# RWKV-7 chunk recurrence: evacuation of the eighth power, the early input products and the diagonal decay blocks rescheduled across the Vector, Scalar and Tensor engines

A Trainium2 kernel in raw Bass, reviewed for correctness before it was run.

## The reference

~~~python
import math
import jax, jax.numpy as jnp
from jax import lax
import numpy as np
D_MODEL = 1024
BATCH = 1
SEQ = 512
DEPTH = 2
CHUNK = 64
N_META = 16
D_FF = 2816
N_BRANCH = 3
BRANCH_W = 512
RW_HEADS = 8
RW_HEAD = 64
RW_LORA_W = 64
RW_LORA_A = 64
RW_LORA_G = 128
RW_COLS = 3 * BRANCH_W + RW_LORA_W + RW_LORA_A + RW_LORA_G
RW_GN_EPS = 64e-5
ML_HEADS = 4
ML_HEAD = 128
ML_CONV = 4
ML_CHUNK = 64
ML_COLS = 4 * BRANCH_W + 2 * ML_HEADS
DSA_HEADS = 8
DSA_HEAD = 64
DSA_LATENT = 128
IDX_HEADS = 8
IDX_HEAD = 64
TOPK_MAX = 256
QBLOCK = 128
DSA_COLS = BRANCH_W + DSA_LATENT + IDX_HEADS * IDX_HEAD + IDX_HEAD + IDX_HEADS
GATE_COLS = N_BRANCH * D_MODEL
N_IN = RW_COLS + ML_COLS + DSA_COLS + GATE_COLS
NORM_EPS = 1e-6
kernel_name = "hybrid_rwkv7_mlstm_dsa_macaron_encoder"
def _split(x, sizes):
    return jnp.split(x, np.cumsum(sizes)[:-1].tolist(), axis=-1)
def _chunk_ids(t_len):
    pos = jnp.arange(t_len)
    return jnp.where(pos < N_META, 0, 1 + (pos - N_META) // CHUNK)
def _rms_norm(x, g):
    xf = x.astype(jnp.float32)
    y = xf * lax.rsqrt(jnp.mean(xf * xf, axis=-1, keepdims=True) + NORM_EPS)
    return (y * g.astype(jnp.float32)).astype(x.dtype)
def _swiglu(x, w_in, w_out):
    gate, up = jnp.split(x @ w_in, 2, axis=-1)
    return (jax.nn.silu(gate) * up) @ w_out
def _causal_dwconv(x, w, b):
    k_w, c = w.shape
    y = lax.conv_general_dilated(x, w[:, None, :].astype(x.dtype), window_strides=(1,),
                                 padding=[(k_w - 1, 0)], dimension_numbers=("NWC", "WIO", "NWC"),
                                 feature_group_count=c)
    return y + b
def _rwkv7_scan(r, w, k, v, kh, a):
    b, _, h, n = r.shape
    def step(s, xs):
        r_t, w_t, k_t, v_t, kh_t, a_t = xs
        sk = jnp.einsum("bhvk,bhk->bhv", s, kh_t)
        s = (s * w_t[:, :, None, :] - sk[..., None] * (a_t * kh_t)[:, :, None, :]
             + v_t[..., None] * k_t[:, :, None, :])
        return s, jnp.einsum("bhvk,bhk->bhv", s, r_t)
    xs = tuple(jnp.moveaxis(t, 1, 0) for t in (r, w, k, v, kh, a))
    _, y = lax.scan(step, jnp.zeros((b, h, n, n), jnp.float32), xs)
    return jnp.moveaxis(y, 0, 1)
def _rwkv7_mixer(p, mu, w0, w_up, a0, a_up, g_up, k_k, k_a, r_k, gn_gain, gn_bias):
    bsz, t_len, _ = p.shape
    f32 = jnp.float32
    prev = jnp.pad(p, ((0, 0), (1, 0), (0, 0)))[:, :-1]
    p = p + (prev - p) * mu
    r, k, v, w_lo, a_lo, g_lo = _split(p, (BRANCH_W, BRANCH_W, BRANCH_W, RW_LORA_W, RW_LORA_A, RW_LORA_G))
    d = (w0 + jnp.tanh(w_lo) @ w_up).astype(f32)
    decay = jnp.exp(-math.exp(-0.5) * jax.nn.sigmoid(d))
    a = jax.nn.sigmoid(a0 + a_lo @ a_up)
    gate = jax.nn.sigmoid(g_lo) @ g_up
    def heads(t):
        return t.astype(f32).reshape(bsz, t_len, RW_HEADS, RW_HEAD)
    kappa = heads(k * k_k)
    kh = kappa / jnp.maximum(jnp.sqrt(jnp.sum(kappa * kappa, axis=-1, keepdims=True)), 1e-12)
    k = k * (1.0 + (a - 1.0) * k_a)
    r_h, k_h, v_h, a_h = heads(r), heads(k), heads(v), heads(a)
    w_h = decay.reshape(bsz, t_len, RW_HEADS, RW_HEAD)
    y = _rwkv7_scan(r_h, w_h, k_h, v_h, kh, a_h)
    mean = jnp.mean(y, axis=-1, keepdims=True)
    var = jnp.mean((y - mean) ** 2, axis=-1, keepdims=True)
    y = (y - mean) * lax.rsqrt(var + RW_GN_EPS)
    y = y * gn_gain.astype(f32).reshape(RW_HEADS, RW_HEAD) + gn_bias.astype(f32).reshape(RW_HEADS, RW_HEAD)
    y = y + jnp.sum(r_h * k_h * r_k.astype(f32), axis=-1, keepdims=True) * v_h
    return (y.reshape(bsz, t_len, BRANCH_W) * gate.astype(f32)).astype(p.dtype)
def _mlstm_mixer(p, conv_w, conv_b, i_bias, f_bias, norm_gain):
    bsz, t_len, _ = p.shape
    f32 = jnp.float32
    qk, v, o, ig, fg = _split(p, (2 * BRANCH_W, BRANCH_W, BRANCH_W, ML_HEADS, ML_HEADS))
    qk = jax.nn.silu(_causal_dwconv(qk, conv_w, conv_b))
    q, k = jnp.split(qk, 2, axis=-1)
    nc = -(-t_len // ML_CHUNK)
    pad = nc * ML_CHUNK - t_len
    def to_chunks(t):
        t = jnp.pad(t.astype(f32), [(0, 0), (0, pad)] + [(0, 0)] * (t.ndim - 2))
        t = t.reshape((bsz, nc, ML_CHUNK) + t.shape[2:])
        return jnp.transpose(t, (1, 0, 3, 2) + tuple(range(4, t.ndim)))
    hd = (bsz, t_len, ML_HEADS, ML_HEAD)
    q_c = to_chunks(q.reshape(hd))
    k_c = to_chunks(k.reshape(hd)) * ML_HEAD ** -0.5
    v_c = to_chunks(v.reshape(hd))
    ig_c = to_chunks(ig + i_bias)
    lf_c = jax.nn.log_sigmoid(to_chunks(fg + f_bias))
    tril = jnp.tril(jnp.ones((ML_CHUNK, ML_CHUNK), bool))
    def step(carry, xs):
        c_st, n_st, m_st = carry
        q_t, k_t, v_t, i_t, lf_t = xs
        b = jnp.cumsum(lf_t, axis=-1)
        g_tot = b[..., -1]
        log_d = jnp.where(tril, b[..., :, None] - b[..., None, :] + i_t[..., None, :], -jnp.inf)
        m_j = jnp.maximum(b + m_st[..., None], jnp.max(log_d, axis=-1))
        s = jnp.einsum("bhjd,bhsd->bhjs", q_t, k_t) * jnp.exp(log_d - m_j[..., None])
        inter = jnp.exp(b + m_st[..., None] - m_j)
        num = jnp.einsum("bhjs,bhsd->bhjd", s, v_t) + inter[..., None] * jnp.einsum("bhvk,bhjk->bhjv", c_st, q_t)
        den = jnp.sum(s, axis=-1) + inter * jnp.einsum("bhk,bhjk->bhj", n_st, q_t)
        h = num / jnp.maximum(jnp.abs(den), jnp.exp(-m_j))[..., None]
        w_log = g_tot[..., None] - b + i_t
        m_new = jnp.maximum(g_tot + m_st, jnp.max(w_log, axis=-1))
        wgt = jnp.exp(w_log - m_new[..., None])
        dec = jnp.exp(g_tot + m_st - m_new)
        c_st = dec[..., None, None] * c_st + jnp.einsum("bhsv,bhsk->bhvk", wgt[..., None] * v_t, k_t)
        n_st = dec[..., None] * n_st + jnp.einsum("bhs,bhsk->bhk", wgt, k_t)
        return (c_st, n_st, m_new), h
    init = (jnp.zeros((bsz, ML_HEADS, ML_HEAD, ML_HEAD), f32),
            jnp.zeros((bsz, ML_HEADS, ML_HEAD), f32),
            jnp.zeros((bsz, ML_HEADS), f32))
    _, h = lax.scan(step, init, (q_c, k_c, v_c, ig_c, lf_c))
    h = jnp.transpose(h, (1, 0, 3, 2, 4)).reshape(bsz, nc * ML_CHUNK, ML_HEADS, ML_HEAD)[:, :t_len]
    h = h * lax.rsqrt(jnp.mean(h * h, axis=-1, keepdims=True) + NORM_EPS)
    h = h.reshape(bsz, t_len, BRANCH_W) * norm_gain.astype(f32)
    return (jax.nn.sigmoid(o.astype(f32)) * h).astype(p.dtype)
def _dsa_mixer(p, kv_norm, w_uk, w_uv, top_k):
    bsz, t_len, _ = p.shape
    f32 = jnp.float32
    q, c_kv, q_idx, k_idx, w_idx = _split(p, (BRANCH_W, DSA_LATENT, IDX_HEADS * IDX_HEAD, IDX_HEAD, IDX_HEADS))
    c_kv = _rms_norm(c_kv, kv_norm)
    q = q.reshape(bsz, t_len, DSA_HEADS, DSA_HEAD)
    q_lat = jnp.einsum("bthd,hdc->bthc", q, w_uk) * DSA_HEAD ** -0.5
    q_idx = q_idx.reshape(bsz, t_len, IDX_HEADS, IDX_HEAD)
    w_idx = w_idx * (IDX_HEADS * IDX_HEAD) ** -0.5
    cid = _chunk_ids(t_len)
    nb = -(-t_len // QBLOCK)
    pad = nb * QBLOCK - t_len
    def blocks(t):
        t = jnp.pad(t, [(0, 0), (0, pad)] + [(0, 0)] * (t.ndim - 2))
        return jnp.moveaxis(t.reshape((bsz, nb, QBLOCK) + t.shape[2:]), 1, 0)
    q_cid = jnp.pad(cid, (0, pad), mode="edge").reshape(nb, QBLOCK)
    def attend(args):
        ql, qi, wi, qc = args
        s = jnp.einsum("bqhd,bkd->bqhk", qi, k_idx)
        score = jnp.einsum("bqhk,bqh->bqk", jax.nn.relu(s), wi).astype(f32)
        allowed = cid[None, :] <= qc[:, None]
        score = jnp.where(allowed[None], score, -jnp.inf)
        top_s, top_i = lax.top_k(score, top_k)
        valid = jnp.isfinite(top_s)
        kv = jax.vmap(lambda c, i: c[i])(c_kv, top_i)
        logits = jnp.einsum("bqhc,bqkc->bqhk", ql, kv).astype(f32)
        logits = jnp.where(valid[:, :, None, :], logits, -jnp.inf)
        prob = jax.nn.softmax(logits, axis=-1).astype(kv.dtype)
        return jnp.einsum("bqhk,bqkc->bqhc", prob, kv)
    o = lax.map(attend, (blocks(q_lat), blocks(q_idx), blocks(w_idx), q_cid))
    o = jnp.moveaxis(o, 0, 1).reshape(bsz, nb * QBLOCK, DSA_HEADS, DSA_LATENT)[:, :t_len]
    y = jnp.einsum("bthc,hcd->bthd", o, w_uv)
    return y.reshape(bsz, t_len, BRANCH_W)
def setup_inputs(seed: int = 0) -> dict:
    key = jax.random.key(seed)
    ks = iter(jax.random.split(key, 32))
    f32 = jnp.float32
    def nrm(shape, scale):
        return jax.random.normal(next(ks), shape, f32) * scale
    return {
        "x": nrm((BATCH, SEQ, D_MODEL), 1.0),
        "meta_tokens": nrm((N_META, D_MODEL), 1.0),
        "norm_gain": 1.0 + nrm((DEPTH, 6, D_MODEL), 0.02),
        "ffn_w_in": nrm((DEPTH, 2, D_MODEL, 2 * D_FF), D_MODEL ** -0.5),
        "ffn_w_out": nrm((DEPTH, 2, D_FF, D_MODEL), D_FF ** -0.5),
        "w_in": nrm((DEPTH, D_MODEL, N_IN), D_MODEL ** -0.5),
        "rw_mu": jax.random.uniform(next(ks), (DEPTH, RW_COLS), f32),
        "rw_w0": jnp.linspace(-6.5, -1.5, BRANCH_W, dtype=f32) + nrm((DEPTH, BRANCH_W), 0.1),
        "rw_w_up": nrm((DEPTH, RW_LORA_W, BRANCH_W), RW_LORA_W ** -0.5),
        "rw_a0": nrm((DEPTH, BRANCH_W), 0.1),
        "rw_a_up": nrm((DEPTH, RW_LORA_A, BRANCH_W), RW_LORA_A ** -0.5),
        "rw_g_up": nrm((DEPTH, RW_LORA_G, BRANCH_W), RW_LORA_G ** -0.5),
        "rw_k_k": 0.85 + nrm((DEPTH, BRANCH_W), 0.02),
        "rw_k_a": 1.0 + nrm((DEPTH, BRANCH_W), 0.02),
        "rw_r_k": nrm((DEPTH, RW_HEADS, RW_HEAD), 0.1),
        "rw_gn_gain": 1.0 + nrm((DEPTH, BRANCH_W), 0.02),
        "rw_gn_bias": nrm((DEPTH, BRANCH_W), 0.02),
        "ml_conv_w": nrm((DEPTH, ML_CONV, 2 * BRANCH_W), ML_CONV ** -0.5),
        "ml_conv_b": nrm((DEPTH, 2 * BRANCH_W), 0.02),
        "ml_i_bias": nrm((DEPTH, ML_HEADS), 0.1),
        "ml_f_bias": jnp.linspace(3.0, 6.0, ML_HEADS, dtype=f32) + nrm((DEPTH, ML_HEADS), 0.1),
        "ml_norm_gain": 1.0 + nrm((DEPTH, BRANCH_W), 0.02),
        "dsa_kv_norm": 1.0 + nrm((DEPTH, DSA_LATENT), 0.02),
        "dsa_w_uk": nrm((DEPTH, DSA_HEADS, DSA_HEAD, DSA_LATENT), DSA_HEAD ** -0.5),
        "dsa_w_uv": nrm((DEPTH, DSA_HEADS, DSA_LATENT, DSA_HEAD), DSA_LATENT ** -0.5),
        "w_branch": nrm((DEPTH, N_BRANCH, BRANCH_W, D_MODEL), BRANCH_W ** -0.5),
        "w_out": nrm((DEPTH, D_MODEL, D_MODEL), D_MODEL ** -0.5),
    }
def reference(x, meta_tokens, norm_gain, ffn_w_in, ffn_w_out, w_in, rw_mu, rw_w0, rw_w_up, rw_a0,
              rw_a_up, rw_g_up, rw_k_k, rw_k_a, rw_r_k, rw_gn_gain, rw_gn_bias, ml_conv_w, ml_conv_b,
              ml_i_bias, ml_f_bias, ml_norm_gain, dsa_kv_norm, dsa_w_uk, dsa_w_uv, w_branch, w_out):
    bsz, seq, d = x.shape
    top_k = min(TOPK_MAX, seq // 4)
    h = jnp.concatenate([jnp.broadcast_to(meta_tokens.astype(x.dtype)[None], (bsz, N_META, d)), x], axis=1)
    t_len = seq + N_META
    for l in range(DEPTH):
        g = norm_gain[l]
        h = h + 0.5 * _rms_norm(_swiglu(_rms_norm(h, g[0]), ffn_w_in[l, 0], ffn_w_out[l, 0]), g[1])
        u = _rms_norm(h, g[2])
        p_rw, p_ml, p_dsa, p_gate = _split(u @ w_in[l], (RW_COLS, ML_COLS, DSA_COLS, GATE_COLS))
        y_rw = _rwkv7_mixer(p_rw, rw_mu[l], rw_w0[l], rw_w_up[l], rw_a0[l], rw_a_up[l], rw_g_up[l],
                            rw_k_k[l], rw_k_a[l], rw_r_k[l], rw_gn_gain[l], rw_gn_bias[l])
        y_ml = _mlstm_mixer(p_ml, ml_conv_w[l], ml_conv_b[l], ml_i_bias[l], ml_f_bias[l], ml_norm_gain[l])
        y_dsa = _dsa_mixer(p_dsa, dsa_kv_norm[l], dsa_w_uk[l], dsa_w_uv[l], top_k)
        branches = jnp.stack([y_rw, y_ml, y_dsa], axis=2)
        proj = jnp.einsum("btgc,gcd->btgd", branches, w_branch[l])
        gates = jax.nn.sigmoid(p_gate.reshape(bsz, t_len, N_BRANCH, d))
        mixed = jnp.sum(gates * proj, axis=2) @ w_out[l]
        h = h + _rms_norm(mixed, g[3])
        h = h + 0.5 * _rms_norm(_swiglu(_rms_norm(h, g[4]), ffn_w_in[l, 1], ffn_w_out[l, 1]), g[5])
    return h[:, N_META:]
_drawn_inputs = setup_inputs
def setup_inputs(seed=0):
    import zlib
    import numpy as np
    out = dict(_drawn_inputs(seed))
    spreads = {}
    factors = {'rw_k_k': 3.073,
     'rw_gn_gain': 2.938,
     'ml_conv_b': 2.812,
     'ml_i_bias': 64.0,
     'ml_norm_gain': 2.836,
     'dsa_kv_norm': 3.766}
    for name, (base, spread) in spreads.items():
        noise = np.random.default_rng([zlib.crc32(name.encode()), seed]).standard_normal(out[name].shape)
        drawn = base * np.exp(spread * noise) if base else spread * noise
        out[name] = __import__('jax').numpy.asarray(drawn.astype(out[name].dtype))
    for name, factor in factors.items():
        out[name] = (out[name] * factor).astype(out[name].dtype)
    return out
~~~

## The kernel before

This version passed the check below.

Parts that the change does not touch are left out, as marked.

~~~python
import math
from contextlib import ExitStack
import numpy as np
import concourse.bass as bass
from concourse import mybir
F32 = mybir.dt.float32
F32R = mybir.dt.float32r
ALU = mybir.AluOpType
ACT = mybir.ActivationFunctionType
AX = mybir.AxisListType.X
ds = bass.ds
P = 128
D_MODEL, SEQ, N_META, DEPTH, D_FF = 1024, 512, 16, 2, 2816
T = SEQ + N_META
H2 = T // 2
KD = D_MODEL // P
KF = D_FF // P
BW = 512
RW_COLS, ML_COLS = 1792, 2056
C_IG = RW_COLS + 2048
C_DSA = RW_COLS + ML_COLS
C_KIDX = C_DSA + BW + P + 512
C_GATE = C_KIDX + 64 + 8
N_IN = C_GATE + 3 * D_MODEL
EPS = 1e-6
GN_EPS = 64e-5
CH = 16
GC = 3
NC = T // CH
NG = T // (CH * GC)
TOPK = 128
FILL, TAKEN, NEG = -3.0e38, -3.3e38, -1.0e30
DECAY = -math.exp(-0.5)
G_NORM, G_CONVW, G_CONVB, G_MU, G_W0, G_A0, G_KK, G_KA, G_RK, G_GG, G_GB, G_MLN, G_KVN = (
    0, 48, 80, 88, 102, 106, 110, 114, 118, 122, 126, 130, 134)
G_END = 135
T_R, T_K, T_V, T_WA, T_G = 0, 4, 8, 12, 13
T_MQ, T_MK, T_MV, T_MO = 14, 18, 22, 26
T_DQ, T_CKV, T_QI = 30, 34, 35
NPROJ = 39
QT = [(0, N_META)] + [(N_META + P * j, P) for j in range(SEQ // P)]
ST_ = [(s, min(P, T - s)) for s in range(0, T, P)]
# ... lines 43 to 56 left out
def build_program(nc, x, meta_tokens, norm_gain, ffn_w_in, ffn_w_out, w_in, rw_mu, rw_w0, rw_w_up,
# ... lines 58 to 61 left out
    with ctx:
        sems, names, named, signals = [], {}, {}, []
        def sem(name):
            s = ctx.enter_context(nc.semaphore(name))
# ... lines 66 to 73 left out
        def sb(stack, name, shape, dt=F32, side="left"):
            names[name] = names.get(name, 0) + 1
            return stack.enter_context(nc.sbuf_tensor(f"{name}_{names[name]}", shape, dt, side=side))
        PS = ctx.enter_context(nc.psum_tensor("PS", [P, 8, 512], F32))
# ... lines 78 to 229 left out
        class Lead:
# ... lines 231 to 283 left out
            def tensor_post(self, pe):
                self.column_sums(ssq[:, 2], True, False)
                self.column_sums(ssq[:, 1], False, True).then_inc(S("summed"), 1)
                self.occupy(pe, 4)
                self.spread_out(pe, 0)
# ... lines 289 to 307 left out
            def vector(self, v):
# ... lines 309 to 329 left out
                if self.later:
                    own(nc.vector.tensor_scalar(halves(rs[:]), self.wide_sums, 1.0 / D_MODEL, EPS, ALU.mult, ALU.add))
                    v.sem_inc(S("sums_read"), 1)
                    nc.vector.reciprocal(rs[:], rs[:]).then_inc(S("recip"), 1)
                    return
# ... lines 335 to 349 left out
        def phase_post_norm(st):
            lead = Lead(st, None, None, (4, 6, 0), False)
            with nc.Block() as block:
                @block.scalar
# ... lines 354 to 385 left out
        def phase_ffn(hh, hl, l, which, pre, gain):
            with ExitStack() as st:
                R = 4
                W, WH, WL = (sb(st, n, [P, R, 4, P], dt) for n, dt in (("W", F32), ("W_high", F32R), ("W_low", F32R)))
# ... lines 390 to 393 left out
                NI = KF // 2
                NIN = 2 * 2 * KF
                PARTS = tuple((k0, min(4, KF - k0)) for k0 in range(0, KF, 4))
                NOUT = len(PARTS) * KD
# ... lines 398 to 401 left out
                with nc.Block() as block:
                    @block.sync
                    def _(sp):
                        def load(n, r, src):
                            sp.wait_ge(S("split"), n + 1)
                            sp.sem_inc(S("asked"), 1)
                            sp.dma_start(W[:, r, 0:src.shape[1]], src).then_inc(landed[r], 16)
                        sp.sem_inc(S("split"), R)
                        for n, (t, k0) in enumerate(first):
                            load(n, n % R, wi[:, k0:k0 + 4, t // 2 * P + t % 2 * D_FF:t // 2 * P + t % 2 * D_FF + P])
# ... lines 412 to 422 left out
                    def _(g):
                        def low(n, r, nk):
                            g.wait_ge(S("high"), n + 1)
                            g.sem_inc(S("pool_passed"), 1)
                            g.tensor_tensor(WL[:, r, 0:nk], W[:, r, 0:nk], WH[:, r, 0:nk].bitcast(F32), ALU.subtract
                                            ).then_inc(S("split"), 1)
# ... lines 429 to 434 left out
                    def _(pe):
# ... lines 436 to 442 left out
                        def tile(i, s):
                            pe.wait_ge(dve_evac, 4 * i + s + 1)
                            for q in range(2):
                                pe.wait_ge(S("split"), 8 * i + 2 * s + q + 1 + R)
                                for j in range(4):
                                    product(s, (2 * s + q) % R, j, 4 * q + j)
                        pe.sem_inc(S("unit_done"), R)
                        lead.tensor_post(pe)
                        for k in range(KD):
# ... lines 452 to 457 left out
                            lead.tensor_square(pe, k)
                        pe.sem_inc(dve_evac, 4)
                        pe.wait_ge(S("sums_read"), 1)
                        tile(0, 2)
# ... lines 462 to 488 left out
                    def _(act):
                        def high(n, turn, r, nk):
                            act.wait_ge(landed[r], 16 * turn + 16)
                            act.wait_ge(S("unit_done"), n + 1)
                            act.sem_inc(S("act_passed"), 1)
                            nc.scalar.activation(WH[:, r, 0:nk], W[:, r, 0:nk], ACT.Copy).then_inc(S("high"), 1)
                        def silu(i, j):
# ... lines 496 to 520 left out
                    def _(v):
# ... lines 522 to 524 left out
                        with v.Fori(0, NI) as i:
                            for j in range(2):
# ... lines 527 to 530 left out
                                v.wait_ge(S("gate_out"), 2 * i + j + 1)
                                v.sem_inc(dve_evac, 1)
                                v.wait_ge(S("unit_done"), 8 * i + 4 * j + 4 + R)
                                nc.vector.tensor_tensor(halves(hid[:, j]), ps(1), halves(rs[:]), ALU.mult
# ... lines 535 to 552 left out
        def phase_merge(gates, y_of, mh, ml, l, gain, st):
            R = 4
            W, WH, WL = (sb(st, n, [P, R, 4, P], dt) for n, dt in (("W", F32), ("W_high", F32R), ("W_low", F32R)))
# ... lines 556 to 567 left out
            NU = len(units)
# ... lines 569 to 571 left out
            NG = 2 * KD
            done = S("unit_done")
            out = Out(st, gain, 1.0, done)
            with nc.Block() as block:
# ... lines 576 to 658 left out
                def _(v):
                    own = Chain(v, dve_own)
                    tt = nc.vector.tensor_tensor
                    def y_low(s):
                        for k in range(4):
                            v.wait_ge(S("y_high"), 4 * s + k + 1)
                            tt(yl[:, k], y_of[s][:, k], yh[:, k].bitcast(F32), ALU.subtract).then_inc(S("y_low"), 1)
                    y_low(0)
                    out.gains(v)
                    for m in range(KD):
                        v.wait_ge(done, at_unit["b", 0, m, 0] + 1)
                        v.wait_ge(S("first_gate"), m + 1)
                        tt(halves(gates[:, m]), branch_ps(m), halves(gates[:, m]), ALU.mult).then_inc(S("multiplied"), 1)
                    for s in (1, 2):
                        y_low(s)
                        for m in range(KD):
# ... lines 675 to 677 left out
                            v.wait_ge(act_evac, n + 1)
                            tt(halves(part[:, q % 2]), branch_ps(q), halves(gt[:, n % 4]), ALU.mult
                               ).then_inc(S("multiplied"), 1)
                            v.wait_ge(S("multiplied"), q + 1)
                            own(tt(x, x, part[:, q % 2], ALU.add))
                            if s == 2:
                                own(nc.vector.tensor_copy(mh[:, m], x))
                                tt(ml[:, m], x, mh[:, m].bitcast(F32), ALU.subtract).then_inc(S("mixture"), 1)
                    out.add(v)
        def phase_end(st):
# ... lines 688 to 713 left out
        def phase_rwkv(pj, pj_dsa, tok, y_of, l, st):
# ... lines 715 to 742 left out
            RAW = 4
            lead = Lead(early, [s4[:, i] for i in range(4)], G_NORM + 2 * KD, (0, 2, 1), False)
            ORDER = (T_WA,) + tuple(range(T_K, T_K + 4)) + (T_G,) + tuple(range(T_R, T_R + 4)) + tuple(
                range(T_V, T_V + 4))
# ... lines 747 to 762 left out
            with nc.Block() as block:
# ... lines 764 to 782 left out
                def _(v):
# ... lines 784 to 789 left out
                    def mix(i):
                        t = ORDER[i]
                        v.wait_ge(S("d_out"), i + 1)
                        own(nc.vector.scalar_tensor_tensor(
                            out=pj[:, t, 1:T], in0=raw[:, i % RAW, 0:T - 1], scalar=col(G_MU, t), in1=pj[:, t, 1:T],
                            op0=ALU.mult, op1=ALU.add))
                        v.sem_inc(S("mixed"), 1)
                    mix(0)
                    for m in range(4):
# ... lines 799 to 815 left out
                    for m in range(4):
                        mix(10 + m)
                        v.wait_ge(S("kappa_spread"), m + 1)
                        own(nc.vector.tensor_tensor(halves(kh[:, m]), halves(kh[:, m]), spread2(m), ALU.mult))
                        v.sem_inc(S("kappa_scaled"), 1)
                    v.wait_ge(S("sigmoid"), 8)
                    for m in range(4):
# ... lines 823 to 829 left out
                    own(nc.vector.tensor_tensor(p_c, by_chunk(kh), by_chunk(s1[:]), ALU.mult))
                    v.sem_inc(S("kh_used"), 1)
                    own(nc.vector.tensor_tensor(r_, r_, s2[:], ALU.mult))
                    ends = by_chunk(s2[:])[:, :, :, CH - 1:CH].broadcast_to([P, NC, 4, CH])
# ... lines 834 to 841 left out
                def _(act):
# ... lines 843 to 850 left out
                    act.wait_ge(S("omm"), 1)
                    lead.scalar(act, lambda act, k: dense.after(act, 0 if k is None else 4, False)
                                if k in (None, 5) else None)
                    dense.after(act, 8, False)
                    dense.after(act, 12, False)
                    dense.after(act, 16)
                    act.wait_ge(S("mixed"), 1)
# ... lines 858 to 951 left out
            sg = sb(rec, "sg", [P, 2, GC, 5, 64])
            tk = sb(rec, "tk", [P, 2, GC, 3, 64])
            rr = sb(rec, "rr", [P, GC, P])
            bm, vm, um, mm, nn = (sb(rec, n, [P, GC, 4, 64]) for n in ("bm", "vm", "um", "mm", "nn"))
            n2, n4 = (sb(rec, n, [P, GC, 2, 64]) for n in ("n2", "n4"))
            n8, za, zb, qp = (sb(rec, n, [P, GC, 64]) for n in ("n8", "za", "zb", "qp"))
            xx = sb(rec, "xx", [P, GC, 2, 64])
            state = sb(rec, "state", [P, 4, 64])
            V, BT, CT = range(3)
            X_P, X_V = range(2)
            PAR = (slice(0, 64), slice(64, P))
            gw = GC * CH
            tps = PS[:, 3:5].rearrange("p a b -> p (a b)")[:, 0:768].rearrange("p (c k n) -> p c k n", c=GC, k=4)
            nps = PS[:, 5, 0:GC * P].rearrange("p (c k n) -> p c k n", c=GC, k=2)
            solved = PS[:, 5, 0:GC * P].rearrange("p (c k n) -> p c k n", c=GC, k=2)
            wps = PS[:, 0, 0:GC * 64].rearrange("p (c n) -> p c n", c=GC)
            zps = PS[:, 1, 256:256 + GC * 64].rearrange("p (c n) -> p c n", c=GC)
            sps = PS[:, 6, 0:256].rearrange("p (a n) -> p a n", a=4)
            yps = PS[:, 7, 0:GC * 64].rearrange("p (c n) -> p c n", c=GC)
            n_ps = (PS[:, 3, 0:256], PS[:, 3, 256:512], PS[:, 4, 0:256])
            flat = lambda t: t.rearrange("p a n -> p (a n)")
            def tokens(t, g, c):
                t0 = g * gw + c * CH
                return t[:, :, t0:t0 + CH]
            with nc.Block() as block:
                @block.vector
                def _(v):
                    own = Chain(v, dve_own)
                    tt = nc.vector.tensor_tensor
                    def add_inputs(p, c):
                        v.wait_ge(S("stepped"), GC * p + c + 1)
                        if c == 0:
                            v.wait_ge(S("inputs_out"), p + 1)
                        tt(state[:], sps, nn[:, c], ALU.add).then_inc(S("state"), 1)
                    nc.vector.memset(state[:], 0.0).then_inc(S("state"), 1)
                    for g in range(NG):
                        s = g % 2
                        if g:
                            add_inputs(g - 1, 0)
                        v.wait_ge(S("products"), g + 1)
                        tt(sg[:, s].rearrange("p c k n -> p c (k n)"), PS[:, 0:GC, 0:320],
                           flat(causal[:]).unsqueeze(1).broadcast_to([P, GC, 320]), ALU.mult
                           ).then_inc(S("masked"), 1)
                        v.wait_ge(S("masked"), g + 1)
                        own(tt(za[:], sg[:, s, :, 0], eye2[:].unsqueeze(1).broadcast_to([P, GC, 64]), ALU.add))
                        if g:
                            add_inputs(g - 1, 1)
                        v.wait_ge(S("squared"), 3 * g + 1)
                        own(nc.vector.tensor_copy(n2[:], nps))
                        v.sem_inc(S("powers"), 1)
                        v.wait_ge(S("squared"), 3 * g + 2)
                        nc.vector.tensor_copy(n4[:], nps)
                        own(tt(zb[:], zps, za[:], ALU.add))
                        v.sem_inc(S("powers"), 1)
                        if g:
                            add_inputs(g - 1, 2)
                        for c in range(GC):
                            w = s2[:, :, g * gw + (c + 1) * CH - 1:g * gw + (c + 1) * CH]
                            tt(mm[:, c], eye2[:].unsqueeze(1).broadcast_to([P, 4, 64]),
                               w.broadcast_to([P, 4, 64]), ALU.mult)
                        v.wait_ge(S("squared"), 3 * g + 3)
                        nc.vector.tensor_copy(n8[:], nps[:, :, 0])
                        own(tt(za[:], zps, zb[:], ALU.add))
                        v.sem_inc(S("powers"), 1)
                        v.wait_ge(S("last_factor"), g + 1)
                        tt(zb[:], zps, za[:], ALU.add).then_inc(S("inverse"), 1)
                        v.wait_ge(S("solution"), g + 1)
                        tt(um[:], xx[:, :, X_V].unsqueeze(2).broadcast_to([P, GC, 4, 64]),
                           pairmask[:].unsqueeze(1).broadcast_to([P, GC, 4, 64]), ALU.mult
                           ).then_inc(S("solution_masked"), 1)
                        v.wait_ge(S("transfer"), g + 1)
                        for c in range(GC):
                            tt(qp[:, c].rearrange("p (a t) -> p a t", a=4), zps[:, c].rearrange("p (a t) -> p a t", a=4),
                               tokens(r_, g, c), ALU.add)
                        own(tt(mm[:].rearrange("p c a n -> p c (a n)"), mm[:].rearrange("p c a n -> p c (a n)"),
                               PS[:, 0:GC, 0:256], ALU.add))
                        v.sem_inc(S("transfer_out"), 1)
                    for c in range(GC):
                        add_inputs(NG - 1, c)
                @block.scalar
                def _(act):
                    copy = lambda dst, src: nc.scalar.activation(dst, src, ACT.Copy)
                    def y_out(p):
                        act.wait_ge(S("stepped"), GC * p + GC)
                        for c in range(GC):
                            last = copy(tokens(yb, p, c), yps[:, c].rearrange("p (a t) -> p a t", a=4))
                        last.then_inc(S("y_out"), 1)
                    for g in range(NG):
                        s = g % 2
                        act.wait_ge(S("turned"), g + 1)
                        copy(tk[:, s], tps[:, :, 1:4]).then_inc(S("rows"), 1)
                        copy(rr[:, :, 0:64], tps[:, :, 0])
                        act.wait_ge(S("read_in"), g + 1)
                        copy(rr[:, :, 64:P], wps).then_inc(S("sides"), 1)
                        if g:
                            y_out(g - 1)
                        act.wait_ge(S("solved"), g + 1)
                        copy(xx[:], solved).then_inc(S("solution"), 1)
                        act.wait_ge(S("inputs"), g + 1)
                        copy(nn[:].rearrange("p c a n -> p (c a n)"),
                             PS[:, 3:5].rearrange("p a b -> p (a b)")[:, 0:768]).then_inc(S("inputs_out"), 1)
                    y_out(NG - 1)
                @block.gpsimd
                def _(p):
                    msk = pairmask[:].unsqueeze(1).broadcast_to([P, GC, 4, 64])
                    for g in range(NG):
                        p.wait_ge(S("rows"), g + 1)
                        if g:
                            p.wait_ge(S("inputs"), g)
                        p.tensor_tensor(bm[:], tk[:, g % 2, :, BT].unsqueeze(2).broadcast_to([P, GC, 4, 64]), msk,
                                        ALU.mult)
                        p.tensor_tensor(vm[:], tk[:, g % 2, :, V].unsqueeze(2).broadcast_to([P, GC, 4, 64]), msk,
                                        ALU.mult).then_inc(S("rows_masked"), 1)
                @block.tensor
                def _(pe):
                    def both(dst, lhs, rhs, start=True, stop=True):
                        for sl in PAR:
                            last = nc.tensor.matmul(dst(sl), lhs(sl), rhs(sl), start=start, stop=stop,
                                                    skip_group_check=True)
                        return last
                    def step(p, s, c):
                        if c == 0:
                            if p:
                                pe.wait_ge(S("y_out"), p)
                            pe.wait_ge(S("transfer_out"), p + 1)
                        both(lambda sl: yps[sl, c], lambda sl: tk[sl, s, c, V], lambda sl: sg[sl, s, c, 3], stop=False)
                        both(lambda sl: yps[sl, c], lambda sl: xx[sl, c, X_V], lambda sl: sg[sl, s, c, 1], start=False,
                             stop=False)
                        pe.wait_ge(S("state"), GC * p + c + 1)
                        for a in range(4):
                            both(lambda sl: sps[sl, a], lambda sl: mm[sl, c, a], lambda sl: state[sl, a])
                        for a in range(4):
                            last = both(lambda sl: yps[sl, c, a * CH:(a + 1) * CH], lambda sl: state[sl, a],
                                        lambda sl: qp[sl, c, a * CH:(a + 1) * CH], start=False, stop=a == 3)
                        last.then_inc(S("stepped"), 1)
                    for g in range(NG):
# ... lines 1088 to 1090 left out
                        for c in range(GC):
                            whole = lambda t, sl: t[sl, GC * g + c].rearrange("p a t -> p (a t)")
                            for k, lhs, rhs in ((0, b_c, p_c), (2, c_c, p_c), (4, p_c, b_c)):
                                both(lambda sl: PS[sl, c, 64 * k:64 * k + 64], lambda sl: whole(lhs, sl),
                                     lambda sl: whole(rhs, sl))
                            for k, lhs in ((1, b_c), (3, c_c)):
                                last = both(lambda sl: PS[sl, c, 64 * k:64 * k + 64], lambda sl: whole(lhs, sl),
                                            lambda sl: tokens(r_[sl], g, c))
                        last.then_inc(S("products"), 1)
                        if g:
                            pe.wait_ge(S("inputs_out"), g)
                        for c in range(GC):
                            whole = lambda t, sl: t[sl, GC * g + c].rearrange("p a t -> p (a t)")
                            for k, src in enumerate((p_c, v_c, bt_c, ct_c)):
                                last = both(lambda sl: tps[sl, c, k], lambda sl: whole(src, sl), lambda sl: eye2[sl])
                        last.then_inc(S("turned"), 1)
                        if g:
                            step(g - 1, 1 - s, 1)
                        pe.wait_ge(S("masked"), g + 1)
                        for c in range(GC):
                            both(lambda sl: nps[sl, c, 0], lambda sl: sg[sl, s, c, 0], lambda sl: sg[sl, s, c, 4])
                            last = both(lambda sl: nps[sl, c, 1], lambda sl: sg[sl, s, c, 4], lambda sl: sg[sl, s, c, 0])
                        last.then_inc(S("squared"), 1)
                        pe.wait_ge(S("rows"), g + 1)
                        for c in range(GC):
                            last = both(lambda sl: wps[sl, c], lambda sl: sg[sl, s, c, 2], lambda sl: tk[sl, s, c, V])
                        last.then_inc(S("read_in"), 1)
                        pe.wait_ge(S("powers"), 3 * g + 1)
                        for c in range(GC):
                            both(lambda sl: nps[sl, c, 0], lambda sl: n2[sl, c, 1], lambda sl: n2[sl, c, 0])
                            both(lambda sl: nps[sl, c, 1], lambda sl: n2[sl, c, 0], lambda sl: n2[sl, c, 1])
                            last = both(lambda sl: zps[sl, c], lambda sl: n2[sl, c, 0], lambda sl: za[sl, c])
                        last.then_inc(S("squared"), 1)
                        if g:
                            step(g - 1, 1 - s, 2)
                        pe.wait_ge(S("powers"), 3 * g + 2)
                        for c in range(GC):
                            both(lambda sl: nps[sl, c, 0], lambda sl: n4[sl, c, 1], lambda sl: n4[sl, c, 0])
                            last = both(lambda sl: zps[sl, c], lambda sl: n4[sl, c, 0], lambda sl: zb[sl, c])
                        last.then_inc(S("squared"), 1)
                        pe.wait_ge(S("powers"), 3 * g + 3)
                        for c in range(GC):
                            last = both(lambda sl: zps[sl, c], lambda sl: n8[sl, c], lambda sl: za[sl, c])
                        last.then_inc(S("last_factor"), 1)
                        pe.wait_ge(S("sides"), g + 1)
                        pe.wait_ge(S("inverse"), g + 1)
                        for c in range(GC):
                            last = both(lambda sl: PS[sl, 5, c * P:(c + 1) * P], lambda sl: zb[sl, c],
                                        lambda sl: rr[sl, c])
                        last.then_inc(S("solved"), 1)
                        pe.wait_ge(S("rows_masked"), g + 1)
                        for c in range(GC):
                            both(lambda sl: n_ps[c][sl], lambda sl: tk[sl, s, c, CT], lambda sl: flat(vm[sl, c]),
                                 start=c != 1, stop=False)
                        pe.wait_ge(S("solution"), g + 1)
                        for c in range(GC):
                            both(lambda sl: zps[sl, c], lambda sl: xx[sl, c, X_P], lambda sl: sg[sl, s, c, 1])
                            last = both(lambda sl: PS[sl, c, 0:256], lambda sl: xx[sl, c, X_P],
                                        lambda sl: flat(bm[sl, c]))
                        last.then_inc(S("transfer"), 1)
                        pe.wait_ge(S("solution_masked"), g + 1)
                        for c in range(GC):
                            last = both(lambda sl: n_ps[c][sl], lambda sl: tk[sl, s, c, BT],
                                        lambda sl: flat(um[sl, c]), start=False)
                        last.then_inc(S("inputs"), 1)
                    for c in range(GC):
                        step(NG - 1, (NG - 1) % 2, c)
            clear()
            rec.close()
            with nc.Block() as block:
                y = yb
                pair = lambda q: PS[:, 2 * q:2 * q + 2, 0:H2]
                B_PAIR, S_PAIR, G_PAIR = (1, 2, 1, 2), (3, 1, 3, 1), (0, 2, 0, 2)
                @block.vector
                def _(v):
                    own = Chain(v, dve_own)
                    stt = nc.vector.scalar_tensor_tensor
                    def bonus_terms(m):
                        stt(out=s2[:, m].rearrange("p (c t) -> p c t", t=CH), in0=r_[:, m].rearrange(
                            "p (c t) -> p c t", t=CH), scalar=col(G_RK, m), in1=c_c[:, :, m],
                            op0=ALU.mult, op1=ALU.mult).then_inc(S("bonus_terms"), 1)
                    def bonus_out(m):
                        v.wait_ge(S("bonus"), m + 1)
                        nc.vector.tensor_tensor(halves(s1[:, m]), pair(B_PAIR[m]), halves(v_[:, m]), ALU.mult
                                                ).then_inc(S("bonus_out"), 1)
                    def scaled(m):
                        v.wait_ge(S("var_spread"), m + 1)
                        nc.vector.tensor_tensor(y[:, m], y[:, m], spread(S_PAIR[m]), ALU.mult
                                                ).then_inc(S("scaled"), 1)
                    def joined(m):
                        v.wait_ge(S("scaled"), m + 1)
                        v.wait_ge(S("bonus_out"), m + 1)
                        stt(out=y[:, m], in0=y[:, m], scalar=col(G_GG, m), in1=s1[:, m], op0=ALU.mult, op1=ALU.add
# ... lines 1184 to 1267 left out
        class Dense:
            UK, RING = 4, 3
            def __init__(self, st, wv, columns, put, banks, pair=False):
                self.W = sb(st, "dW", [P, self.RING, self.UK, P])
                self.WH = sb(st, "dW_high", [P, self.RING, self.UK, P], F32R)
# ... lines 1273 to 1351 left out
        def phase_dsa(pj, tok, pj_ml, y_of, l, st):
            H = 8
# ... lines 1354 to 1366 left out
            sq = lg[:, 2]
            flat = lambda b: PS[:, b:b + 2].rearrange("p a n -> p (a n)")
            ckv = pj[:, CKV]
            NQ = len(QT)
# ... lines 1371 to 1373 left out
            START = (8, 4, 4)
            TWO, THREE = ((2, 2), (2, 2)), ((1, 2), (1, 2), (1, 1))
            PER_STEP = (TWO + THREE + TWO + TWO + THREE + TWO + TWO) * 2 + ((0, 0),) * H
# ... lines 1377 to 1386 left out
            with nc.Block() as block:
# ... lines 1388 to 1397 left out
                def _(pe):
                    def index(j, hd):
# ... lines 1400 to 1405 left out
                        for k0, k1 in spans(t0 + n):
                            last = nc.tensor.matmul(flat(2 * q)[0:n, k0:k1], pj[b:b + 64, QI + hd // 2, t0:t0 + n],
                                                    pj[b:b + 64, KI, k0:k1], start=True, stop=True)
                        last.then_inc(S("index"), 1)
                    def logits(j, hd):
# ... lines 1411 to 1416 left out
                        for k0, k1 in spans(t0 + n):
                            last = nc.tensor.matmul(flat(2 * q)[0:n, k0:k1], qlat[:, hd, t0:t0 + n],
                                                    pj[:, CKV, k0:k1], start=True, stop=True)
                        last.then_inc(S("logits"), 1)
# ... lines 1421 to 1493 left out
                def _(act):
                    def relus(j, hd):
# ... lines 1496 to 1498 left out
                        if s >= 2:
                            act.wait_ge(S("scored"), s - 1)
                        nc.scalar.activation(relu[0:n1, q, 0:nk1], flat(2 * q)[0:n1, 0:nk1], ACT.Relu
                                             ).then_inc(S("relu"), 1)
                    def exponentials(j, hd):
# ... lines 1504 to 1572 left out
                def _(v):
                    own = Chain(v, dve_own)
                    assert TOPK == 16 * H
                    def scores(j):
                        n, nk = QT[j][1], sum(QT[j])
                        for hd in range(H):
# ... lines 1579 to 1583 left out
                            else:
                                own(nc.vector.scalar_tensor_tensor(
                                    out=score[0:n, 0:nk], in0=relu[0:n, q, 0:nk], scalar=wi[0:n, j, hd:hd + 1],
                                    in1=score[0:n, 0:nk], op0=ALU.mult, op1=ALU.add))
                            v.sem_inc(S("scored"), 1)
                        own(nc.vector.memset(score[0:64, nk - 64:nk], FILL))
                    def select(j):
# ... lines 1591 to 1607 left out
                    for j, (t0, n) in enumerate(QT):
# ... lines 1609 to 1612 left out
                        def maxima(hd):
# ... lines 1614 to 1618 left out
                            own(nc.vector.tensor_tensor_reduce(
                                out=lg[0:n, q, 0:nk], in0=flat(2 * (hd % 2))[0:n, 0:nk], in1=bias[0:n, j % 2, 0:nk],
                                scale=1.0, scalar=TAKEN, op0=ALU.add, op1=ALU.max, accum_out=stat[0:n, q, 0:1]))
                            v.sem_inc(S("logits_out"), 1)
                            own(nc.vector.tensor_scalar(stat[0:n, q, 1:2], stat[0:n, q, 0:1], -1.0, None, ALU.mult))
                            v.sem_inc(S("max"), 1)
                        maxima(0)
                        maxima(1)
# ... lines 1627 to 1644 left out
        def phase_mlstm(pj, tok, gates, y_of, l, st):
            H = 4
            MQ, MK, MV, MO = 0, 4, 8, 12
            NS = len(ST_)
# ... lines 1649 to 1661 left out
            rq = sb(st, "ml_rq", [P, 4 * len(ST_)])
            flat = lambda b: PS[:, b:b + 2].rearrange("p a n -> p (a n)")
            hy = y_of[1]
            put = lambda act, t, ps: nc.scalar.activation(halves(gates[:, t]), ps, ACT.Copy)
# ... lines 1666 to 1668 left out
            START = (16, 6, 34)
            PER_STEP = (2, 2, 2, 1, 1) + (0,) * (len(steps) - NS)
            given = [sum(START) + sum(PER_STEP[0:e + 1]) for e in range(len(steps))]
            assert given[-1] == KD * dense.tiles
            SHIFT = 512 - P
            out_bank = lambda hd: 4 + 2 * (hd % 2)
            sums = lambda hd: PS[:, out_bank(hd), 64:64 + 4 * NS]
            hsums = lambda hd: PS[:, out_bank(hd), 128:128 + 4 * NS]
            shifted = lambda b: flat(b)[:, SHIFT:SHIFT + T]
            pair = lambda b: PS[:, b:b + 2, 0:H2]
            SPREAD = (4, 0, 4, 0)
            H_SPREAD = (0, 2, 4, 6)
# ... lines 1681 to 1683 left out
            with nc.Block() as block:
# ... lines 1685 to 1691 left out
                def _(pe):
# ... lines 1693 to 1727 left out
                    def spread_factor(hd):
                        pe.wait_ge(S("factor"), hd + 1)
                        for j, (t0, n) in enumerate(ST_):
                            last = nc.tensor.matmul(flat(H_SPREAD[hd])[:, t0:t0 + n],
                                                    rq[0:n, 4 * j + hd:4 * j + hd + 1].broadcast_to([n, P]),
                                                    ident[0:n, 0:n], start=True, stop=True)
# ... lines 1734 to 1809 left out
                def _(v):
                    own = Chain(v, dve_own)
                    tt = nc.vector.tensor_tensor
                    def convolve(m):
                        own(nc.vector.tensor_scalar(
                            cv[:, m], pj[:, m], prm[:, G_CONVW + 24 + m:G_CONVW + 25 + m],
                            prm[:, G_CONVB + m:G_CONVB + m + 1], ALU.mult, ALU.add))
                        for back in (1, 2, 3):
                            c = G_CONVW + 8 * (3 - back) + m
                            own(nc.vector.scalar_tensor_tensor(
                                out=cv[:, m, back:T], in0=pj[:, m, 0:T - back], scalar=prm[:, c:c + 1],
                                in1=cv[:, m, back:T], op0=ALU.mult, op1=ALU.add))
                        v.sem_inc(S("convolved"), 1)
                    convolve(MQ)
                    v.wait_ge(loaded, 32)
                    v.wait_ge(S("gates_turned"), 1)
                    for g, dst in ((1, gf), (0, gi)):
# ... lines 1827 to 1829 left out
                        own(last)
                        v.sem_inc(S("gates_in"), 1)
                    convolve(MK)
                    v.wait_ge(S("softplus"), 1)
# ... lines 1834 to 1836 left out
                    own(nc.vector.tensor_tensor(tmp4[:], gi[:], bsum[:], ALU.subtract))
                    v.sem_inc(S("a"), 1)
                    own(nc.vector.tensor_tensor_scan(msum[:], tmp4[:], tmp4[:], 0.0, ALU.max, ALU.max))
                    own(nc.vector.tensor_tensor(bsum[:], bsum[:], msum[:], ALU.add))
                    own(nc.vector.tensor_scalar(msum[:], msum[:], -1.0, None, ALU.mult))
                    v.sem_inc(S("m"), 1)
                    own(nc.vector.tensor_scalar(bsum[:], bsum[:], -1.0, 85.0, ALU.mult, ALU.min))
                    v.sem_inc(S("floor_log"), 1)
# ... lines 1845 to 1854 left out
                    def decay(e):
# ... lines 1856 to 1861 left out
                        nc.vector.tensor_scalar(dd[0:n, e % 3, s0:T], nmb[0:n, hd, s0:T], at[0:n, i, hd:hd + 1], 0.0,
                                                ALU.add, ALU.min).then_inc(S("decay_log"), 1)
                    def both(dst, src, hd):
                        nc.vector.tensor_copy(dst[:, hd:16:4], src[:, hd:16:4])
                        own(nc.vector.tensor_copy(dst[0:rest, 16 + hd:17 + hd], src[0:rest, 16 + hd:17 + hd]))
# ... lines 1867 to 1884 left out
                    def factor(hd):
                        r = rq[:, hd::4]
                        tt(r, r, den[:, hd::4], ALU.mult).then_inc(S("factor"), 1)
                    def normalized(hd):
                        v.wait_ge(S("h_spread"), hd + 1)
# ... lines 1890 to 2038 left out
_INS = ["x", "meta_tokens", "norm_gain", "ffn_w_in", "ffn_w_out", "w_in", "rw_mu", "rw_w0", "rw_w_up", "rw_a0",
        "rw_a_up", "rw_g_up", "rw_k_k", "rw_k_a", "rw_r_k", "rw_gn_gain", "rw_gn_bias", "ml_conv_w", "ml_conv_b",
        "ml_i_bias", "ml_f_bias", "ml_norm_gain", "dsa_kv_norm", "dsa_w_uk", "dsa_w_uv", "w_branch", "w_out"]
def kernel(**inputs):
# ... lines 2043 to 2046 left out
    for name in _INS:
        a = np.ascontiguousarray(inputs[name])
        arrays[f"in_{name}"] = a
        args.append(nc.dram_tensor(f"in_{name}", a.shape, mybir.dt.from_np(a.dtype), kind="ExternalInput").ap())
    args.append(nc.dram_tensor("out_0", (1, SEQ, D_MODEL), F32, kind="ExternalOutput").ap())
# ... lines 2052 to 2055 left out
~~~

## The change

The change shortens the serial path through the triangular inverse of each group of three chunks. The evacuation of the eighth power (`n8`) moves from the Vector to the Scalar engine under a new semaphore `eighth`, so that the Vector engine can form `za` at the same time. The independent `own_inputs` products fill the Tensor engine's waits around `last_factor`, `inverse` and `solution`. The Vector engine builds the diagonal `mm` blocks after it has released `inverse`, while the Tensor and Scalar engines produce the solution.

~~~diff
--- before.py
+++ after.py
@@ -1004,18 +1004,16 @@
                         own(tt(zb[:], zps, za[:], ALU.add))
                         v.sem_inc(S("powers"), 1)
                         if g:
                             add_inputs(g - 1, 2)
+                        v.wait_ge(S("squared"), 3 * g + 3)
+                        tt(za[:], zps, zb[:], ALU.add).then_inc(S("powers"), 1)
+                        v.wait_ge(S("last_factor"), g + 1)
+                        tt(zb[:], zps, za[:], ALU.add).then_inc(S("inverse"), 1)
                         for c in range(GC):
                             w = s2[:, :, g * gw + (c + 1) * CH - 1:g * gw + (c + 1) * CH]
                             tt(mm[:, c], eye2[:].unsqueeze(1).broadcast_to([P, 4, 64]),
                                w.broadcast_to([P, 4, 64]), ALU.mult)
-                        v.wait_ge(S("squared"), 3 * g + 3)
-                        nc.vector.tensor_copy(n8[:], nps[:, :, 0])
-                        own(tt(za[:], zps, zb[:], ALU.add))
-                        v.sem_inc(S("powers"), 1)
-                        v.wait_ge(S("last_factor"), g + 1)
-                        tt(zb[:], zps, za[:], ALU.add).then_inc(S("inverse"), 1)
                         v.wait_ge(S("solution"), g + 1)
                         tt(um[:], xx[:, :, X_V].unsqueeze(2).broadcast_to([P, GC, 4, 64]),
                            pairmask[:].unsqueeze(1).broadcast_to([P, GC, 4, 64]), ALU.mult
                            ).then_inc(S("solution_masked"), 1)
@@ -1044,8 +1042,10 @@
                         act.wait_ge(S("read_in"), g + 1)
                         copy(rr[:, :, 64:P], wps).then_inc(S("sides"), 1)
                         if g:
                             y_out(g - 1)
+                        act.wait_ge(S("squared"), 3 * g + 3)
+                        copy(n8[:], nps[:, :, 0]).then_inc(S("eighth"), 1)
                         act.wait_ge(S("solved"), g + 1)
                         copy(xx[:], solved).then_inc(S("solution"), 1)
                         act.wait_ge(S("inputs"), g + 1)
                         copy(nn[:].rearrange("p c a n -> p (c a n)"),
@@ -1127,22 +1127,26 @@
                         for c in range(GC):
                             both(lambda sl: nps[sl, c, 0], lambda sl: n4[sl, c, 1], lambda sl: n4[sl, c, 0])
                             last = both(lambda sl: zps[sl, c], lambda sl: n4[sl, c, 0], lambda sl: zb[sl, c])
                         last.then_inc(S("squared"), 1)
+                        def own_inputs(c):
+                            both(lambda sl: n_ps[c][sl], lambda sl: tk[sl, s, c, CT], lambda sl: flat(vm[sl, c]),
+                                 start=c != 1, stop=False)
+                        pe.wait_ge(S("sides"), g + 1)
+                        pe.wait_ge(S("rows_masked"), g + 1)
+                        own_inputs(0)
                         pe.wait_ge(S("powers"), 3 * g + 3)
+                        pe.wait_ge(S("eighth"), g + 1)
                         for c in range(GC):
                             last = both(lambda sl: zps[sl, c], lambda sl: n8[sl, c], lambda sl: za[sl, c])
                         last.then_inc(S("last_factor"), 1)
-                        pe.wait_ge(S("sides"), g + 1)
+                        own_inputs(1)
                         pe.wait_ge(S("inverse"), g + 1)
                         for c in range(GC):
                             last = both(lambda sl: PS[sl, 5, c * P:(c + 1) * P], lambda sl: zb[sl, c],
                                         lambda sl: rr[sl, c])
                         last.then_inc(S("solved"), 1)
-                        pe.wait_ge(S("rows_masked"), g + 1)
-                        for c in range(GC):
-                            both(lambda sl: n_ps[c][sl], lambda sl: tk[sl, s, c, CT], lambda sl: flat(vm[sl, c]),
-                                 start=c != 1, stop=False)
+                        own_inputs(2)
                         pe.wait_ge(S("solution"), g + 1)
                         for c in range(GC):
                             both(lambda sl: zps[sl, c], lambda sl: xx[sl, c, X_P], lambda sl: sg[sl, s, c, 1])
                             last = both(lambda sl: PS[sl, c, 0:256], lambda sl: xx[sl, c, X_P],
~~~

## The check

The check is the build for the chip, then a run in the instruction-level simulator with its race detector on. The run must end, and the outputs must be finite and agree with the reference within bounds. The ways it can end:

A. it passes
B. a data race: two accesses to the same memory (SBUF, PSUM or DRAM) that nothing orders, a PSUM bank conflict among them
C. a semaphore race: a wait that different increments can meet, or an increment or clear that is not ordered with a wait and can change what the wait sees
D. deadlock or hang: instructions wait on each other for ever, whether the build finds the cycle, the simulator stops, or the run times out
E. NaN or inf turns up in an output or on the way
F. wrong values: finite, but they differ from the reference by more than the check allows
G. a read of memory that was never written or still holds another tile's data, or an access out of bounds
H. the build refuses the kernel: no space, an operand or instruction that the hardware rules do not allow, or a check of the builder such as low-precision accumulation
I. the chip stops the program with an error

## The review, before the run

**`mm`, the place that deserves the least trust.** Three instructions `tt(mm[:, c], eye2..., w..., ALU.mult)` write `mm` and carry no semaphore. Later in the trip `own(tt(mm[:]..., mm[:]..., PS[:, 0:GC, 0:256], ALU.add))` reads and rewrites all of it on the same engine.

In the old order, `own(tt(za[:], zps, zb[:], ALU.add))` came after the three writes. `own` must wait for its instruction to complete, because the code relies on that when it follows `own` with a bare `v.sem_inc(...)`. That wait therefore covered the three `mm` writes as well.

In the new order the `za` add has only `.then_inc(S("powers"), 1)`, and it stands before the `mm` writes. After them the Vector engine runs:
- wait `solution` g+1
- `um`, which increments `solution_masked`
- wait `transfer` g+1
- three `qp` adds
- the `mm` add

Neither wait proves the `mm` writes complete. `transfer` follows `solution`, which follows `solved`, which follows `inverse`. `inverse` is attached to the `zb` add, issued before the `mm` writes. `solution_masked` is issued after them, but the Tensor engine waits on it only after posting `transfer`, and the Vector engine never waits on it. No path leads from completion of the `mm` writes to the read, from trip g=0 on.

Program order alone is not what this file relies on. It waits on its own `masked` before reading `sg`, and on its own `scaled` and `bonus_out` in `joined`. The Trainium skill's page "VectorE: DVE Perf Modes" says the pipeline drain does not make a same-engine read-after-write safe. The same page measured that one intervening Vector instruction removed the staleness, and here there are four. A detector that requires a semaphore path would still report the pair. Values would probably come out right.

**`mm` against the Tensor engine.** `step(g-1, …, 2)` reads the old `mm`. `add_inputs(g - 1, 2)` waits `stepped` 3g before the rewrite. Safe.

**`n8`.** The Scalar engine writes it after `squared` 3g+3 and the Tensor engine reads it after `eighth` g+1. The next write waits for `squared` 3g+6, which follows that read in Tensor order. Safe.

**Bank 5.** The Scalar read of `nps[:, :, 0]` ends before `eighth`. The next write there, `solved`, comes after that wait. The Vector engine does not read bank 5 meanwhile.

**Banks 3 and 4.** `own_inputs` overwrites `tps`. Both Scalar reads of `tps` precede the `sides` increment, and the wait on `sides` moved ahead of `own_inputs(0)`. In bank 3, c=0 starts and clears the bits, c=1 with `start=False` overwrites clear bits, and the later `um` products accumulate. The interleaved matmuls go to banks 1 and 5, so the bits survive.

**`za`, `zb` and bank 1.** The `zb` add reads `za` after `last_factor`, which the Tensor engine posts only after `powers` 3g+3. The same chain orders the rewrite of `zps`.

**Counts.** `powers` still rises by three per trip, twice by `sem_inc` and once by completion, and each step is separated by a wait on `squared`. `eighth` rises once per trip against a wait for g+1. `squared` has a second waiter and an unchanged count.

**Deadlock.** The Scalar engine reaches `n8` after `y_out(g-1)`, which needs `stepped` 3g. The Tensor engine issues that before `squared` 3g+3. `sides` needs `read_in`, already posted. `rows_masked` needs `rows` and the previous `inputs`. There is no cycle.

**Masked operands.** `vm` is guarded by `rows_masked`, and the Pool engine rewrites it only after the previous trip's `inputs`. Safe.

**Shapes and numerics.** `n8` and `nps[:, :, 0]` are both [P, 3, 64] fp32, and the arithmetic is unchanged. One extra named semaphore should fit.

Chances: A 0.11, B 0.81, C 0.03, D 0.01, E 0.01, F 0.01, G 0.01, H 0.01, I 0.00.

Forecast: B

## The result

The version failed with a data race.

~~~text
RaceCondition: Single-core race (core 0)
READ(mm_1) without proper synchronization with prior op WRITE(mm_1) which is DVE instruction #265, but this READ is only synchronized with DVE instructions through #264.
Prior Instruction I-5540 : DVE TensorTensor out=[dt.float32@mm_1_set:[[768, 128], [1, 256]]] in=[dt.float32@eye2_1_set:[[64, 128], [0, 4], [1, 64]], dt.float32@rw_s1_1_set+15:[[2112, 128], [528, 4], [0, 64]]] op=AluOpType.mult 
Current Instruction I-5549 : DVE TensorTensor out=[dt.float32@mm_1_set:[[768, 128], [1, 768]]] in=[dt.float32@mm_1_set:[[768, 128], [1, 768]], dt.float32@PS_set:[[4096, 128], [512, 3], [1, 256]]] op=AluOpType.add  update:S[dve_own]++1
~~~

## The repair

A later version passed the same check. Against the failing version:

~~~diff
--- before.py
+++ after.py
@@ -1006,27 +1006,28 @@
                         if g:
                             add_inputs(g - 1, 2)
                         v.wait_ge(S("squared"), 3 * g + 3)
                         tt(za[:], zps, zb[:], ALU.add).then_inc(S("powers"), 1)
                         v.wait_ge(S("last_factor"), g + 1)
                         tt(zb[:], zps, za[:], ALU.add).then_inc(S("inverse"), 1)
                         for c in range(GC):
                             w = s2[:, :, g * gw + (c + 1) * CH - 1:g * gw + (c + 1) * CH]
                             tt(mm[:, c], eye2[:].unsqueeze(1).broadcast_to([P, 4, 64]),
-                               w.broadcast_to([P, 4, 64]), ALU.mult)
+                               w.broadcast_to([P, 4, 64]), ALU.mult).then_inc(S("decayed"), 1)
                         v.wait_ge(S("solution"), g + 1)
                         tt(um[:], xx[:, :, X_V].unsqueeze(2).broadcast_to([P, GC, 4, 64]),
                            pairmask[:].unsqueeze(1).broadcast_to([P, GC, 4, 64]), ALU.mult
                            ).then_inc(S("solution_masked"), 1)
                         v.wait_ge(S("transfer"), g + 1)
                         for c in range(GC):
                             tt(qp[:, c].rearrange("p (a t) -> p a t", a=4), zps[:, c].rearrange("p (a t) -> p a t", a=4),
                                tokens(r_, g, c), ALU.add)
+                        v.wait_ge(S("decayed"), GC * (g + 1))
                         own(tt(mm[:].rearrange("p c a n -> p c (a n)"), mm[:].rearrange("p c a n -> p c (a n)"),
                                PS[:, 0:GC, 0:256], ALU.add))
                         v.sem_inc(S("transfer_out"), 1)
                     for c in range(GC):
                         add_inputs(NG - 1, c)
                 @block.scalar
                 def _(act):
                     copy = lambda dst, src: nc.scalar.activation(dst, src, ACT.Copy)
                     def y_out(p):
~~~

## Which parts matter

Each of these was run through the same check:

- only the part of the repair at lines 1015 to 1015 (from `w.broadcast_to([P, 4, 64]), ALU.mult)`) of the failing version: failed with a data race, as before
- only the part of the repair at lines 1024 to 1024 (from `own(tt(mm[:].rearrange("p c a n -> p c (a n)"), mm[:].rearrange("p c a`) of the failing version: deadlocked ("DeadlockException: Deadlock detected! / simulate(): machine quiescent with 53 timeline(s) still parked — deadlock: /   core 0 I-5550: parked on SemWait { wait: SyncWait { sync_type: semaphore, id: 135, ant_name: Some("signal10"), wait_mode: sem_ge_imm, wait_value: Some(3), wait_reg: None }, receive_overhead_ns: 7 }")

## Why

**The fault.** The change moved the three diagonal writes in the Vector engine's stream:

`tt(mm[:, c], eye2[:].unsqueeze(1).broadcast_to([P, 4, 64]),` … `w.broadcast_to([P, 4, 64]), ALU.mult)`

They now come after the last Vector instruction in the trip whose completion reaches the `mm` add by a semaphore. They carry no increment themselves. The add then reads all of `mm`:

`own(tt(mm[:].rearrange("p c a n -> p (c a n)"), ...`

**Locating the pair.** The prior instruction's second input starts at offset +15 and its output starts at the beginning of `mm`. The code's offset is `g * gw + (c + 1) * CH - 1` with CH = 16, so this is g = 0, c = 0. From I-5540 the stream runs:
- three `mm` writes, 5540 to 5542
- wait `solution`, 5543
- `um`, 5544
- wait `transfer`, 5545
- three `qp` adds, 5546 to 5548
- the `mm` add, 5549, as the message says

**Why "through #264".** The Vector instruction just before `mm[:, 0]` is `tt(zb[:], zps, za[:], ALU.add).then_inc(S("inverse"), 1)`, so it is #264. The Tensor engine waits on `inverse` before `solved`. The Scalar engine waits on `solved` before `solution`, and the Vector engine waits on `solution`. That path proves completion through #264. `transfer` is posted after the Tensor engine's wait on `solution` and proves nothing newer. `solution_masked` comes from a later Vector instruction, but the Tensor engine waits on it only after posting `transfer`. Write #265 is the first uncovered one. The writes for c = 1 and c = 2 are equally uncovered, though the message names only the first.

**Why the old order passed.** The writes stood before both the `own(...)` on `za` and the `zb` add that carries `inverse`. Either one, completing later on the same engine, covered them. Changing `own` to `.then_inc` on `za` is not the fault: that instruction now precedes the writes, and an `own` there would cover nothing after it (not run).

**The repair.** Each write gets `.then_inc(S("decayed"), 1)`. The add is preceded by `v.wait_ge(S("decayed"), GC * (g + 1))`. GC is 3 and NG is 528 / 48 = 11, so there are 33 increments in one run of this loop and its last wait asks for 33. The three increments of the next trip come after this wait in the same stream, so the count cannot be met early.

The partial runs show that both halves are needed.
- The increments alone failed with the race as before, because nothing waited on them.
- The wait alone deadlocked. In code order the three writes that should increment come first and carry no increment; the wait before the `mm` add comes later in the same stream and asks for 3, which is `GC * (0 + 1)` in trip g = 0. No instruction ever raises that semaphore, and the other engines park behind the Vector engine.

The repair adds a real completion order; it does not merely hide the pair. One increment on the c = 2 write with a wait for g + 1 might be enough (not run).

**What has nothing to do with it.** The repair leaves untouched the `n8` copy on the Scalar engine, the `eighth` semaphore and the spread of `own_inputs`. The repaired version passes with them as they are.

**Not settled.** The failing run stopped at the race, so nothing shows whether its values would have been right. The definition of `Chain` is left out; that `own` waits is inferred from its use with a bare `v.sem_inc`.

## On a chip

Probably only the checker objects: four Vector instructions lie between the last `mm` write and the add. The waits on `solution` and `transfer` lie there too, but their chain starts at `inverse`, before the writes, so they may already be met. The Trainium skill's page "VectorE: DVE Perf Modes" says the drain does not make a same-engine read-after-write safe, but measured that one intervening Vector instruction removed the stale read. Nothing shown ran this kernel on a chip, and no semaphore guarantees the order.

## The review in hindsight

The review was right in letter and place. The deciding step was to ask which Vector instruction each later wait proves complete: "`inverse` is attached to the `zb` add, issued before the `mm` writes", and from there "No path leads from completion of the `mm` writes to the read, from trip g=0 on." That is the tool's "through #264". It was also right not to let likely-correct values decide the forecast, since the file already waits on its own `masked`, `scaled` and `bonus_out`.

One omission is real but small. For the old order it credits only the `own` on `za`. The old `zb` add also stood after the `mm` writes and carried `inverse`, so the wait on `solution` covered them as well. Both covers were lost by the move. Naming only `own` could lead a reader to restore `own` on `za` where it now stands, which would order nothing that follows it.

## What to carry to other kernels

When instructions without a semaphore are moved within one engine's stream, list which later completion signals covered them and check that at least one still comes after them and leads to the reader. A wait that returns through other engines proves nothing about instructions issued after the last one on that engine whose completion feeds the chain. Add the increment and the wait together: here the increment alone left the race and the wait alone deadlocked.
